# A change to a kernel

A Trainium2 kernel in Tile for eight cores. Each change is traced through the code before it is run; then its result is given, and at the end why.

## The inputs

From the reference program:

~~~python
D_MODEL = 2048
BATCH = 1
SEQ = 512
DEPTH = 2
CHUNK = 64
Q_BLOCK = 128
N_A = DEPTH // 2
N_B = DEPTH - N_A
RWKV_HEAD = 64
RWKV_HEADS = D_MODEL // RWKV_HEAD
DECAY_LORA = max(32, int(round(1.8 * D_MODEL ** 0.5 / 32)) * 32)
AAA_LORA = max(32, int(round(1.8 * D_MODEL ** 0.5 / 32)) * 32)
GN_EPS = 64e-5
DIFF_HEADS = D_MODEL // 256
DIFF_HEAD_DIM = D_MODEL // DIFF_HEADS // 2
SUBLN_EPS = 1e-5
DEEPNORM_ALPHA = (2.0 * DEPTH) ** 0.25
DEEPNORM_BETA = (8.0 * DEPTH) ** -0.25
LN_EPS = 1e-5
kernel_name = "yoco_rwkv7_diffattn_deepnorm"
_drawn_inputs = setup_float32
def setup_float32(seed: int = 0) -> dict:
    key = jax.random.key(0)
    ks = jax.random.split(key, 32)
    C, H, N, dh = D_MODEL, RWKV_HEADS, RWKV_HEAD, DIFF_HEAD_DIM
    f32 = jnp.float32
    nrm = lambda k, shape, s: jax.random.normal(k, shape, f32) * s
    return {
        "x": jax.random.normal(ks[0], (BATCH, SEQ, C), f32),
        "a_mu_proj": jax.random.uniform(ks[1], (N_A, 4, C), f32),
        "a_mu_lora": jax.random.uniform(ks[2], (N_A, 2, C), f32),
        "a_w_in": nrm(ks[3], (N_A, 4, C, C), C ** -0.5),
        "a_w0": jax.random.uniform(ks[4], (N_A, C), f32, -6.0, 0.0),
        "a_w1": nrm(ks[5], (N_A, C, DECAY_LORA), C ** -0.5),
        "a_w2": nrm(ks[6], (N_A, DECAY_LORA, C), 0.1 * DECAY_LORA ** -0.5),
        "a_a0": nrm(ks[7], (N_A, C), 0.5),
        "a_a1": nrm(ks[8], (N_A, C, AAA_LORA), C ** -0.5),
        "a_a2": nrm(ks[9], (N_A, AAA_LORA, C), 0.3 * AAA_LORA ** -0.5),
        "a_k_k": 0.85 + nrm(ks[10], (N_A, C), 0.05),
        "a_k_a": 1.0 + nrm(ks[11], (N_A, C), 0.05),
        "a_r_k": -0.04 + nrm(ks[12], (N_A, H, N), 0.1),
        "a_gn_g": 1.0 + nrm(ks[13], (N_A, C), 0.05),
        "a_gn_b": nrm(ks[14], (N_A, C), 0.01),
        "a_w_out": nrm(ks[15], (N_A, C, C), C ** -0.5 * DEEPNORM_BETA),
        "w_k_shared": nrm(ks[16], (C, C), C ** -0.5),
        "w_v_shared": nrm(ks[17], (C, C), C ** -0.5),
        "b_w_qg": nrm(ks[18], (N_B, C, 2 * C), C ** -0.5),
        "b_lambda": nrm(ks[19], (N_B, 4, dh), 0.1),
        "b_subln_g": 1.0 + nrm(ks[20], (N_B, 2 * dh), 0.05),
        "b_w_out": nrm(ks[21], (N_B, C, C), C ** -0.5 * DEEPNORM_BETA),
        "ln_g": 1.0 + nrm(ks[22], (DEPTH, C), 0.05),
        "ln_b": nrm(ks[23], (DEPTH, C), 0.01),
    }
def setup_float32(seed=0):
    import zlib
    import numpy as np
    out = dict(_drawn_inputs(seed))
    spreads = {}
    factors = {'a_mu_lora': 5.817,
     'a_w1': 8.0,
     'a_w2': 8.0,
     'a_a1': 2.852,
     'a_a2': 2.835,
     'a_k_k': 7.453,
     'a_k_a': 6.206,
     'a_gn_g': 6.546,
     'a_gn_b': 25.435,
     'b_lambda': 8.0,
     'b_subln_g': 8.0,
     'ln_b': 3.693}
    for name, (base, spread) in spreads.items():
        noise = np.random.default_rng([zlib.crc32(name.encode()), seed]).standard_normal(out[name].shape)
        drawn = base * np.exp(spread * noise) if base else spread * noise
        out[name] = __import__('jax').numpy.asarray(drawn.astype(out[name].dtype))
    for name, factor in factors.items():
        out[name] = (out[name] * factor).astype(out[name].dtype)
    return out
def setup_inputs():
    return {k: jnp.asarray(v).astype(jnp.bfloat16) for k, v in setup_float32(0).items()}
~~~

## The kernel

This version passes the check below.

~~~python
import math
from itertools import islice
from contextlib import ExitStack
from concourse import mybir
import concourse.bass as bass
from concourse.masks import make_identity
F = mybir.ActivationFunctionType
A = mybir.AluOpType
X = mybir.AxisListType.X
BF = mybir.dt.bfloat16
F32 = mybir.dt.float32
SYNC = mybir.DependencyInfo(mybir.DependencyClass.Sync, mybir.DependencyReason.DATA)
T = 512
C = 2048
KT = 16
NT = 4
NB = 4
BT = 128
C0 = math.exp(-0.5)
ALPHA = 4.0 ** 0.25
LAM_INIT = 0.8 - 0.6 * math.exp(-0.3)
GN_EPS = 64e-5
SUB_EPS = 1e-5
LN_EPS = 1e-5
def input_shard_spec():
    c = ("core_a", "core_b", "hbm")
    return {
        "a_w_in": (None, None, None, c),
        "a_w0": (None, c),
        "a_w2": (None, None, c),
        "a_a0": (None, c),
        "a_a2": (None, None, c),
        "a_k_k": (None, c),
        "a_k_a": (None, c),
        "a_r_k": (None, c, None),
        "a_gn_g": (None, c),
        "a_gn_b": (None, c),
        "a_w_out": (None, None, c),
        "w_k_shared": (None, c),
        "w_v_shared": (None, c),
        "b_w_out": (None, None, c),
    }
def kernel(tc, ins, outs):
    with ExitStack() as es:
        _body(tc, ins, outs, es)
def _body(tc, ins, outs, es):
    nc = tc.nc
    V, S, G, PE, SP = nc.vector, nc.scalar, nc.gpsimd, nc.tensor, nc.sync
    out = outs[0]
    P = es.enter_context(tc.sbuf_pool(name="per", bufs=1))
    ps = es.enter_context(tc.psum_pool(name="ps", bufs=1))
    def acc(name, shape=(128, 512), dt=F32):
        return ps.tile(list(shape), dt, name=name, tag="acc", bufs=3)
    def sm(name, shape, dt=F32):
        return ps.tile(list(shape), dt, name=name, tag="sm", bufs=5)
    mm = PE.matmul
    pid_sp = SP.partition_id()
    pid_v = V.partition_id()
    pid_g = G.partition_id()
    yb = [P.tile([128, 8, 2, BT], BF, name=f"yb{b}") for b in range(NB)]
    xb = [P.tile([128, 8, 2, BT], BF, name=f"xb{b}") for b in range(NB)]
    hall = P.tile([96, 8, 2, 64], BF, name="hall")
    st1 = [P.tile([128, 8, 2], F32, name=f"st1{t}") for t in range(NT)]
    st2 = [P.tile([128, 8, 2], F32, name=f"st2{t}") for t in range(NT)]
    xflat = [t[:].rearrange("p r m f -> p (r m f)") for t in xb]
    yflat = [t[:].rearrange("p r m f -> p (r m f)") for t in yb]
    shared = [t[:] for t in yb + xb + [hall] + st1 + st2]
    cc = es.enter_context(tc.collective(replica_groups=[list(range(8))], shared_outs=shared, sems=1 + 6 * NT))
    sems = iter(cc.sems)
    def gather(dst, src, pat):
        sem = next(sems)
        n = cc.remote_dma_broadcast_einops(dst, src, remote_sem=sem, repeat=pat)
        cc.wait_inc(sem, n, acquire=[dst])
    er_ = [slice(0, 64), slice(64, 128)]
    S2 = es.enter_context(tc.sbuf_pool(name="s2", bufs=1))
    pa = es.enter_context(ExitStack())
    SA = pa.enter_context(tc.sbuf_pool(name="sa", bufs=1))
    pr = P.tile([96, 128], BF, name="pr")
    S.dma_start(out=pr[0:64, :], in_=ins["a_mu_proj"][0].rearrange("s (k p) -> (s k) p", p=128))
    S.dma_start(out=pr[64:96, :], in_=ins["a_mu_lora"][0].rearrange("s (k p) -> (s k) p", p=128))
    xtm = []
    for q in range(4):
        if q % 2 == 0:
            xs = P.tile([128, 2, NT, 512], BF, name="xs", tag="w", bufs=4)
        t = xs[:, q % 2]
        SP.dma_start(out=t, in_=ins["x"][0, :, q * 512:(q + 1) * 512].rearrange("(t p) c -> p t c", p=128))
        xtm.append(t)
    wts = {}
    def load_w(name, src, pool=P, tag="w", halves=1, after=None):
        t = wts[name] = pool.tile([128, KT, 256], BF, name="w_" + name, tag=tag, bufs=4 if tag == "w" else 1)
        r = src.rearrange("(k p) c -> p k c", p=128)
        n = KT // halves
        def half(i):
            d = SP.dma_start(out=t[:, i * n:(i + 1) * n], in_=r[:, i * n:(i + 1) * n])
            if after is not None:
                tc.add_manual_dep(d.ins, after.ins.name, SYNC, reason="the exchange goes first")
        if halves == 1:
            half(0)
        return half
    half = load_w("k", ins["a_w_in"][0, 1], halves=2)
    half(0)
    w1 = P.tile([128, KT, 2, 96], BF, name="w1")
    SP.dma_start(out=w1[:, :, 0, :], in_=ins["a_w1"][0].rearrange("(k p) c -> p k c", p=128))
    SP.dma_start(out=w1[:, :, 1, :], in_=ins["a_a1"][0].rearrange("(k p) c -> p k c", p=128))
    half(1)
    pl = P.tile([20, 128], BF, name="pl")
    row = lambda n: ins[n][0].rearrange("(a p) -> a p", p=128)
    for i, n in enumerate(["a_w0", "a_a0", "a_k_k", "a_k_a"]):
        SP.dma_start(out=pl[2 * i:2 * i + 2, :], in_=row(n))
    SP.dma_start(out=pl[8:10, :], in_=ins["a_r_k"][0].rearrange("(a h) p -> a (h p)", a=2))
    SP.dma_start(out=pl[10:12, :], in_=row("a_gn_g"))
    SP.dma_start(out=pl[12:14, :], in_=row("a_gn_b"))
    SP.dma_start(out=pl[14:16, :], in_=ins["ln_g"][0, bass.ds(pid_sp * 256, 256)].rearrange("(a p) -> a p", p=128))
    SP.dma_start(out=pl[16:18, :], in_=ins["ln_b"][0, bass.ds(pid_sp * 256, 256)].rearrange("(a p) -> a p", p=128))
    SP.dma_start(out=pl[18:20, :], in_=row("b_subln_g"))
    w2 = P.tile([96, 2, 256], BF, name="w2")
    SP.dma_start(out=w2[:, 0, :], in_=ins["a_w2"][0])
    SP.dma_start(out=w2[:, 1, :], in_=ins["a_a2"][0])
    load_w("r", ins["a_w_in"][0, 0])
    load_w("v", ins["a_w_in"][0, 2])
    idb = P.tile([128, 128], BF, name="idb")
    make_identity(nc, idb[:])
    ida = P.tile([128, 128], BF, name="ida")
    V.tensor_scalar(ida[:], idb[:], ALPHA, None, A.mult)
    blk2 = P.tile([128, 2], BF, name="blk2")
    G.memset(blk2[:], 0.0)
    G.memset(blk2[0:64, 0:1], 1.0)
    G.memset(blk2[64:128, 1:2], 1.0)
    mG = P.tile([128, 2, 2, 2, 64], BF, name="mG")
    mB, mK = mG[:, 0], mG[:, 1]
    mL = P.tile([128, 2, 64], BF, name="mL")
    idc = P.tile([128, 2, 64], BF, name="idc")
    G.memset(mB[:, :, 0, :], -1.0)
    G.memset(mB[:, :, 1, :], 1.0)
    G.memset(mK, 1.0)
    G.memset(mL[:], -1.0)
    G.memset(idc[:], 1.0)
    for r in er_:
        for m in (mB, mK):
            G.affine_select(out=m[r, :, 0, :], in_=m[r, :, 0, :], pattern=[[0, 2], [1, 64]], base=0,
                            channel_multiplier=-1, compare_op=A.is_gt, fill=0.0)
            G.affine_select(out=m[r, :, 1, :], in_=m[r, :, 1, :], pattern=[[0, 2], [1, 64]], base=0,
                            channel_multiplier=-1, compare_op=A.is_ge, fill=0.0)
        G.affine_select(out=mL[r], in_=mL[r], pattern=[[0, 2], [-1, 64]], base=0,
                        channel_multiplier=1, compare_op=A.is_gt, fill=0.0)
        G.affine_select(out=idc[r], in_=idc[r], pattern=[[0, 2], [-1, 64]], base=0,
                        channel_multiplier=1, compare_op=A.is_equal, fill=0.0)
    m65 = SA.tile([128, 8, 65], F32, name="m65")
    G.memset(m65[:], 1.0)
    G.memset(m65[:, :, 0:1], 0.0)
    mu = P.tile([128, 96], F32, name="mu")
    t_ = sm("mups", (128, 96), BF)
    PE.transpose(t_[:], pr[:], idb[0:96, 0:96])
    V.tensor_copy(mu[:], t_[:])
    xT = SA.tile([128, KT, T], BF, name="xT")
    xxT = SA.tile([128, KT, T], BF, name="xxT")
    def xchunk(q):
        for j in range(4):
            k = 4 * q + j
            tp = sm("xtp", (128, T), BF)
            for t in range(NT):
                PE.transpose(tp[:, t * 128:(t + 1) * 128], xtm[q][:, t, j * 128:(j + 1) * 128], idb[:])
            S.copy(xT[:, k, :], tp[:])
            (G if j == 3 else V).tensor_tensor(xxT[:, k, 1:T], xT[:, k, 0:T - 1], xT[:, k, 1:T], A.subtract)
        G.tensor_scalar(xxT[:, 4 * q:4 * q + 4, 0:1], xT[:, 4 * q:4 * q + 4, 0:1], -1.0, None, A.mult)
    cnt = [0]
    res = {}
    def project(name, s):
        pt = res[name] = [acc(f"{name}p{p}") for p in range(2)]
        w = wts[name]
        mxs = []
        def mix():
            k = len(mxs)
            mx = SA.tile([128, T], BF, name="mx", tag="mx", bufs=8)
            mt = SA.tile([128, T], BF, name="mt", tag="mt", bufs=4)
            c_ = mu[:, s * 16 + k:s * 16 + k + 1]
            i = cnt[0] % 8
            cnt[0] += 1
            if (k >= 7) if name == "k" else i in (0, 2, 4, 5, 6):
                S.activation(mt[:], xxT[:, k, :], F.Copy, scale=c_)
            else:
                V.tensor_scalar(mt[:], xxT[:, k, :], c_, None, A.mult)
            (G if i == 7 and name != "k" else V).tensor_tensor(mx[:], xT[:, k, :], mt[:], A.add)
            mxs.append(mx)
        for k in range(KT):
            while len(mxs) < min(k + 4, KT):
                mix()
            for p in range(2):
                mm(pt[p][:], lhsT=w[:, k, p * 128:(p + 1) * 128], rhs=mxs[k][:], start=(k == 0), stop=(k == KT - 1))
            yield
    def run(a, b=None, start=0, ratio=1.0):
        owed = 0.0
        for i, _ in enumerate(a):
            if b is not None and i >= start:
                owed += ratio
                while owed >= 1:
                    owed -= 1
                    next(b, None)
    kg = project("k", 1)
    for q in range(4):
        xchunk(q)
        if q:
            run(islice(kg, 4))
    lx = yflat[0].rearrange("p (k s t) -> p k s t", k=KT, s=2)
    for s in range(2):
        E, pid = ((V, pid_v), (G, pid_g))[s]
        lt = yflat[1 + s][:, 0:1024].rearrange("p (k t) -> p k t", k=KT)
        m_ = mu[:, 64 + 16 * s:80 + 16 * s].unsqueeze(2).broadcast_to([128, KT, 64])
        E.tensor_tensor(lt, xxT[:, :, bass.ds(pid * 64, 64)], m_, A.mult)
        E.tensor_tensor(lx[:, :, s, :], xT[:, :, bass.ds(pid * 64, 64)], lt, A.add)
    run(kg)
    col = P.tile([128, 20], F32, name="col")
    t_ = sm("plps", (128, 20), BF)
    PE.transpose(t_[:], pl[:], idb[0:20, 0:20])
    V.tensor_copy(col[:], t_[:])
    w0h = P.tile([128, 4], F32, name="w0h")
    V.tensor_scalar(w0h[:], col[:, 0:4], 0.5, None, A.mult)
    hka = P.tile([128, 2], F32, name="hka")
    V.tensor_scalar(hka[:], col[:, 6:8], 0.5, None, A.mult)
    omh = P.tile([128, 2], F32, name="omh")
    V.tensor_scalar(omh[:], col[:, 6:8], -0.5, 1.0, A.mult, A.add)
    hp = sm("hp", (96, 2, 64))
    hmine = P.tile([96, 2, 64], BF, name="hmine")
    for s in range(2):
        for k in range(KT):
            mm(hp[:, s, :], lhsT=w1[:, k, s, :], rhs=lx[:, k, s, :], start=(k == 0), stop=(k == KT - 1))
    S.activation(hmine[:, 0, :], hp[:, 0, :], F.Tanh)
    hold = S.copy(hmine[:, 1, :], hp[:, 1, :])
    gather(hall[:], hmine[:], "R p a f -> S p R a f")
    gng = P.tile([128, 256], BF, name="gng")
    SP.dma_start(out=gng[:], in_=ins["a_gn_g"][0:1, :].broadcast_to([128, 256]))
    load_w("g", ins["a_w_in"][0, 3], after=hold)
    lgb = P.tile([128, 2, 256], BF, name="lgb")
    for i, n in enumerate(("ln_g", "ln_b")):
        SP.dma_start(out=lgb[:, i, :], in_=ins[n][1:2, bass.ds(pid_sp * 256, 256)].broadcast_to([128, 256]))
    lmb = P.tile([128, 4, 128], BF, name="lmb")
    SP.dma_start(out=lmb[:].rearrange("p a d -> p (a d)"),
                 in_=ins["b_lambda"][0].rearrange("a d -> (a d)").unsqueeze(0).broadcast_to([128, 512]))
    load_w("o", ins["a_w_out"][0], after=hold)
    load_w("q", ins["b_w_qg"][0, :, bass.ds(pid_sp * 256, 256)], after=hold)
    load_w("kk", ins["w_k_shared"])
    load_w("vv", ins["w_v_shared"])
    xown = P.tile([128, 2, T], BF, name="xown")
    kb = SA.tile([128, 2, T], BF, name="kb", tag="kvb", bufs=1)
    ab = SA.tile([128, 2, T], BF, name="ab")
    k2 = SA.tile([128, 2, T], BF, name="k2")
    AR = S2.tile([128, 2, 2, T], BF, name="AR")
    Bc = S2.tile([128, 2, T], BF, name="Bc")
    Kc = S2.tile([128, 2, T], BF, name="Kc")
    dcol = S2.tile([128, 2, 8], F32, name="dcol")
    St = {c + 1: S2.tile([128, 2, 128], BF, name=f"st{c}") for c in range(7)}
    for c in St:
        G.memset(St[c][:], 0.0)
    Ep = [SA.tile([128, 8, 65], BF, name=f"ep{p}") for p in range(2)]
    r64 = lambda ap: ap.rearrange("q (c t) -> q c t", t=64)
    def kside():
        kp = res["k"]
        kq = SA.tile([128, 2, T], BF, name="kq", tag="c2", bufs=2)
        for p in range(2):
            S.activation(kq[:, p, :], kp[p][:], F.Square, scale=col[:, 4 + p:5 + p])
            S.copy(kb[:, p, :], kp[p][:])
        yield
        ssp = sm("ssp", (128, NT, 2, 2))
        for t in range(NT):
            for p in range(2):
                mm(ssp[:, t, p, :], lhsT=kq[:, p, t * 128:(t + 1) * 128], rhs=blk2[:], start=True, stop=True)
        rs2 = SA.tile([128, NT, 2, 2], F32, name="rs2")
        V.tensor_scalar(rs2[:], ssp[:], 1e-24, None, A.max)
        V.reciprocal(rs2[:], rs2[:])
        rhl = SA.tile([128, 2, NT, 2, 2], BF, name="rhl")
        V.tensor_copy(rhl[:, 0], rs2[:])
        V.tensor_tensor(rhl[:, 1], rs2[:], rhl[:, 0], A.subtract)
        rse = yflat[3].rearrange("q (a t p i c) -> q a t p i c", a=2, t=NT, p=2, i=2)
        for i in range(2):
            (S.copy if i else G.tensor_copy)(rse[:, i].rearrange("q t p i c -> q (t p i) c"),
                   rhl[:, i].rearrange("q t p i -> q (t p i)").unsqueeze(2).broadcast_to([128, 16, 64]))
        yield
        rsb = SA.tile([128, 2, T], BF, name="rsb", tag="c2", bufs=2)
        for p in range(2):
            rp = sm("rp", (128, T))
            for t in range(NT):
                for i in range(2):
                    mm(rp[:, t * 128:(t + 1) * 128], lhsT=rse[:, i, t, p].rearrange("q i c -> q (i c)"), rhs=idb[:],
                       start=(i == 0), stop=(i == 1))
            S.copy(rsb[:, p, :], rp[:])
        yield
        kk = SA.tile([128, 2, T], BF, name="kk")
        kr = SA.tile([128, 2, T], BF, name="kr", tag="c2", bufs=2)
        for p in range(2):
            V.tensor_scalar(kk[:, p, :], kb[:, p, :], col[:, 4 + p:5 + p], None, A.mult)
            V.tensor_tensor(kr[:, p, :], kk[:, p, :], rsb[:, p, :], A.mult)
        yield
        for p in range(2):
            zp = sm("zp", (128, T))
            mm(zp[:], lhsT=w2[:, 0, p * 128:(p + 1) * 128], rhs=hall[:, :, 0, :], start=True, stop=True)
            za = sm("za", (128, T))
            mm(za[:], lhsT=w2[:, 1, p * 128:(p + 1) * 128], rhs=hall[:, :, 1, :], start=True, stop=True)
            u = SA.tile([128, 8, 65], F32, name="u", tag="u", bufs=2)
            G.memset(u[:, :, 0:1], -1.0)
            S.activation(u[:, :, 1:65], zp[:].rearrange("q (c t) -> q c t", t=64), F.Tanh, bias=w0h[:, p:p + 1], scale=0.5)
            at = SA.tile([128, T], BF, name="at", tag="tb", bufs=7)
            S.activation(at[:], za[:], F.Tanh, bias=w0h[:, 2 + p:3 + p], scale=0.5)
            V.tensor_scalar(u[:], u[:], 1.0, None, A.add)
            c_ = SA.tile([128, 8, 65], F32, name="cs", tag="cs", bufs=2)
            V.tensor_tensor_scan(c_[:].rearrange("q c t -> q (c t)"), m65[:].rearrange("q c t -> q (c t)"),
                                 u[:].rearrange("q c t -> q (c t)"), 0.0, A.mult, A.add)
            V.tensor_scalar(ab[:, p, :], at[:], 0.5, 0.5, A.mult, A.add)
            yield
            en = SA.tile([128, 8, 64], BF, name="en", tag="tb", bufs=7)
            S.activation(en[:], c_[:, :, 1:65], F.Exp, scale=0.5 * C0)
            S.activation(Ep[p][:], c_[:], F.Exp, scale=-0.5 * C0)
            S.activation(dcol[:, p, :], c_[:, :, 64], F.Exp, scale=-0.5 * C0)
            km = SA.tile([128, T], BF, name="km", tag="tb", bufs=7)
            S.activation(km[:], at[:], F.Identity, scale=hka[:, p:p + 1], bias=omh[:, p:p + 1])
            t2 = SA.tile([128, T], BF, name="t2", tag="tb", bufs=7)
            V.tensor_tensor(t2[:], kr[:, p, :], ab[:, p, :], A.mult)
            V.tensor_tensor(r64(Bc[:, p, :]), r64(t2[:]), en[:], A.mult)
            V.tensor_tensor(r64(AR[:, p, 0, :]), r64(kk[:, p, :]), Ep[p][:, :, 0:64], A.mult)
            yield
            V.tensor_tensor(k2[:, p, :], kb[:, p, :], km[:], A.mult)
            V.tensor_tensor(r64(Kc[:, p, :]), r64(k2[:, p, :]), en[:], A.mult)
            yield
        V.tensor_copy(xown[:], xT[:, bass.ds(pid_v * 2, 2), :])
        yield
    mp = es.enter_context(ExitStack())
    mp.enter_context(tc.manual_schedule(engines={mybir.EngineType.PE}))
    ks = kside()
    next(ks)
    run(project("r", 0), ks, start=2, ratio=1.0)
    for _ in ks:
        pass
    rb = SA.tile([128, 2, T], BF, name="rb")
    bs = S2.tile([128, NT, 4], F32, name="bs")
    for p in range(2):
        S.copy(rb[:, p, :], res["r"][p][:])
        V.tensor_tensor(r64(AR[:, p, 1, :]), r64(rb[:, p, :]), Ep[p][:, :, 1:65], A.mult)
    tm, gms, nns, pts, txs, Mt, Qt, vc, bv, ws = {}, {}, {}, {}, {}, {}, {}, {}, {}, {}
    def rside():
        rk = SA.tile([128, 2, T], BF, name="rk", tag="c2", bufs=2)
        for p in range(2):
            V.scalar_tensor_tensor(rk[:, p, :], rb[:, p, :], col[:, 8 + p:9 + p], k2[:, p, :], A.mult, A.mult)
        yield
        bsp = sm("bsp", (128, NT, 2, 2))
        for t in range(NT):
            for p in range(2):
                mm(bsp[:, t, p, :], lhsT=rk[:, p, t * 128:(t + 1) * 128], rhs=blk2[:], start=True, stop=True)
        V.tensor_copy(bs[:], bsp[:].rearrange("q t p i -> q t (p i)"))
        yield
    def g1(t, h):
        return gms[t][:, h % 2, 0, h // 2]
    def g2(t, h):
        return gms[t][:, h % 2, 1, h // 2]
    def gramB(t):
        gp_ = [sm(f"gB{i}", (128, 384)) for i in range(2)]
        gb = [g[:, 0:256].rearrange("q (p b c) -> q p b c", p=2, b=2) for g in gp_]
        lp = [g[:, 256:384].rearrange("q (p c) -> q p c", p=2) for g in gp_]
        for p in range(2):
            for e in range(2):
                tk = slice(t * 128 + e * 64, t * 128 + e * 64 + 64)
                for i in range(2):
                    mm(gb[i][er_[e], p], lhsT=Bc[er_[i], p, tk], rhs=AR[er_[i], p, :, tk], start=True, stop=True)
                for i in range(2):
                    mm(lp[i][er_[e], p], lhsT=AR[er_[i], p, 0, tk], rhs=Bc[er_[i], p, tk], start=True, stop=True)
        gm = gms[t] = xflat[t][:, 1024:2048].rearrange("q (i a p b c) -> q i a p b c", i=2, a=2, p=2, b=2)
        N0 = nns[t] = S2.tile([128, 2, 4, 64], BF, name="nn", tag="nn", bufs=9)
        Pt = pts[t] = S2.tile([128, 4, 64], BF, name="pt", tag="pt", bufs=9)
        for i in range(2):
            V.tensor_tensor(gm[:, i, 0], gb[i], mB, A.mult)
            V.tensor_tensor(N0[:, 0, i::2, :], lp[i], mL[:], A.mult)
            G.tensor_tensor(Pt[:, i::2, :], gm[:, i, 0, :, 0, :], idc[:], A.add)
    def gramK(t):
        gp_ = [sm(f"gK{i}", (128, 2, 2, 64)) for i in range(2)]
        for p in range(2):
            for e in range(2):
                tk = slice(t * 128 + e * 64, t * 128 + e * 64 + 64)
                for i in range(2):
                    mm(gp_[i][er_[e], p], lhsT=Kc[er_[i], p, tk], rhs=AR[er_[i], p, :, tk], start=True, stop=True)
        for i in range(2):
            V.tensor_tensor(gms[t][:, i, 1], gp_[i][:], mK, A.mult)
    def tmt(t):
        ts_ = slice(t * 128, (t + 1) * 128)
        tp = sm("tmp", (128, 6, 128), BF)
        for j, src in enumerate((AR[:, 0, 0, ts_], AR[:, 1, 0, ts_], Bc[:, 0, ts_], Bc[:, 1, ts_],
                                 Kc[:, 0, ts_], Kc[:, 1, ts_])):
            PE.transpose(tp[:, j, :], src, idb[:])
        m_ = tm[t] = xflat[t][:, 0:1024].rearrange("p (a c) -> p a c", a=4)
        S.copy(m_[:, 0:3, :].rearrange("q a c -> q (a c)"), tp[:].rearrange("q a c -> q (a c)"))
    def level(lv, t):
        nn, Pt = nns[t], pts[t]
        last = lv == 5
        nt_ = (lambda r, h: nn[r, 1, h, :]) if lv else (lambda r, h: g1(t, h)[r, 0, :])
        if not last:
            np_ = sm("np", (128, 2, 4, 64))
        if lv:
            pp = sm("pp", (128, 4, 64))
        for h in range(4):
            if not last:
                for r in er_:
                    mm(np_[r, 0, h], lhsT=nt_(r, h), rhs=nn[r, 0, h, :], start=True, stop=True)
                if lv < 4:
                    for r in er_:
                        mm(np_[r, 1, h], lhsT=nn[r, 0, h, :], rhs=nt_(r, h), start=True, stop=True)
            if lv:
                for r in er_:
                    mm(pp[r, h], lhsT=nn[r, 0, h, :], rhs=Pt[r, h, :], start=True, stop=True)
        if not last:
            n2 = nns[t] = S2.tile([128, 2, 4, 64], BF, name="nn", tag="nn", bufs=9)
            if lv < 4:
                S.copy(n2[:], np_[:])
            else:
                S.copy(n2[:, 0], np_[:, 0])
        if lv:
            P2 = pts[t] = S2.tile([128, 4, 64], BF, name="pt", tag="pt", bufs=9)
            V.tensor_tensor(P2[:], pp[:], Pt[:], A.add)
    def txA(t):
        tp = sm("txp", (128, 4, 64))
        for h in range(4):
            for r in er_:
                mm(tp[r, h], lhsT=pts[t][r, h, :], rhs=tm[t][r, 0, h * 64:(h + 1) * 64], start=True, stop=True)
        txs[t] = S2.tile([128, 2, 256], BF, name=f"tx{t}")
        S.activation(txs[t][:, 0, :], tp[:].rearrange("q h c -> q (h c)"), F.Copy, scale=-1.0)
    def mq(t):
        Mt[t] = S2.tile([128, 4, 128], BF, name=f"m{t}")
        Qt[t] = S2.tile([128, 2, 128], BF, name=f"q{t}")
        tx = txs[t]
        mqp = [sm("mq", (128, 3, 128)) for e in range(2)]
        for p in range(2):
            pc = slice(p * 128, (p + 1) * 128)
            for e in range(2):
                mm(mqp[e][:, p, :], lhsT=tx[er_[e], 0, pc], rhs=tm[t][er_[e], 1, pc], start=True, stop=True)
        for h in range(4):
            p, i = h // 2, h % 2
            for e in range(2):
                mm(mqp[e][er_[i], 2, p * 64:p * 64 + 64], lhsT=tx[er_[e], 0, h * 64:(h + 1) * 64],
                   rhs=g1(t, h)[er_[e], 1, :], start=True, stop=True)
        for e in range(2):
            V.tensor_tensor(Mt[t][:, 2 * e:2 * e + 2, :], mqp[e][:, 0:2, :], idb[:].unsqueeze(1).broadcast_to([128, 2, 128]), A.add)
            V.tensor_tensor(Qt[t][:, :, er_[e]], mqp[e][:, 2, :].rearrange("q (p c) -> q p c", p=2),
                            AR[:, :, 1, t * 128 + e * 64:t * 128 + e * 64 + 64], A.add)
    def vt(t):
        tp = sm("vtp", (128, 4, 64), BF)
        for p in range(2):
            PE.transpose(tp[:, 2 * p:2 * p + 2, :].rearrange("q h c -> q (h c)"), vb[:, p, t * 128:(t + 1) * 128], idb[:])
        v4 = tm[t][:, 3, :].rearrange("q (h v) -> q h v", h=4)
        S.copy(v4, tp[:])
        mean = S2.tile([128, 4], F32, name="vmean", tag="vmean", bufs=2)
        V.tensor_reduce(mean[:], v4, axis=X, op=A.add)
        mean2 = S2.tile([128, 4], F32, name="vmean2", tag="vmean2", bufs=2)
        V.tensor_scalar(mean2[:], mean[:], 1.0 / 64, None, A.mult)
        vc[t] = S2.tile([128, 4, 64], BF, name=f"vc{t}")
        V.tensor_tensor(vc[t][:], v4, mean2[:].unsqueeze(2).broadcast_to([128, 4, 64]), A.subtract)
        bv[t] = S2.tile([128, 4, 64], BF, name=f"bv{t}")
        G.tensor_tensor(bv[t][:], v4, bs[:, t, :].unsqueeze(2).broadcast_to([128, 4, 64]), A.mult)
    def wv(t):
        wp = sm("wp", (128, 4, 64))
        for h in range(4):
            for r in er_:
                mm(wp[r, h], lhsT=g2(t, h)[r, 0, :], rhs=vc[t][r, h, :], start=True, stop=True)
        ws[t] = S2.tile([128, 4, 64], BF, name="w_", tag="w_", bufs=4)
        S.copy(ws[t][:], wp[:])
    def txW(t):
        tp = sm("twp", (128, 4, 64))
        for h in range(4):
            for r in er_:
                mm(tp[r, h], lhsT=pts[t][r, h, :], rhs=ws[t][r, h, :], start=True, stop=True)
        S.activation(txs[t][:, 1, :], tp[:].rearrange("q h c -> q (h c)"), F.Copy, scale=-1.0)
    def solver(ts, lv0=0):
        for lv in range(lv0, 6):
            for t in ts:
                level(lv, t)
                yield
        for f in (txA, mq):
            for t in ts:
                f(t)
                yield
    def seq(*gs):
        for g in gs:
            yield from g
    def each(ts, *fs):
        for f in fs:
            for t in ts:
                f(t)
                yield
    sv = seq(each([0, 1], gramB, tmt), rside(), each([0, 1], gramK), solver([0, 1]))
    run(project("v", 2), sv, start=6, ratio=1.0)
    mhalf = P.tile([128, 4], F32, name="mhalf")
    G.memset(mhalf[:], -0.5)
    gn8 = P.tile([128, 256], BF, name="gn8")
    V.tensor_scalar(gn8[:], gng[:], 8.0, None, A.mult)
    vb = S2.tile([128, 2, T], BF, name="vb")
    for p in range(2):
        S.copy(vb[:, p, :], res["v"][p][:])
    rest = seq(sv, each([0, 1], vt, wv, txW))
    run(project("g", 3), rest, start=0, ratio=1.4)
    for _ in rest:
        pass
    mp.close()
    sg = P.tile([128, 2, T], BF, name="sg")
    def gate(p):
        gh = S2.tile([128, T], BF, name="gh", tag="gh", bufs=1)
        gt = S2.tile([128, T], BF, name="gt", tag="gt", bufs=1)
        S.activation(gt[:], res["g"][p][:], F.Tanh, scale=0.5)
        S.activation(gh[:], res["g"][p][:], F.Copy, scale=0.5)
        V.scalar_tensor_tensor(sg[:, p, :], gt[:], 1.0, gh[:], A.add, A.mult)
    pa.close()
    SB = es.enter_context(tc.sbuf_pool(name="sbB", bufs=1))
    load_w("gg", ins["b_w_qg"][0, :, bass.ds(pid_sp * 256 + C, 256)], pool=SB, tag="gg")
    load_w("oo", ins["b_w_out"][0], pool=SB, tag="oo")
    ym = [SB.tile([128, 2, BT], BF, name=f"ym{b}") for b in range(NB)]
    stp, yps, ygs = {}, {}, {}
    def pre(t):
        if t % 2 == 0:
            for e in range(2):
                stp[t, e] = stp[t + 1, e] = sm("stp", (128, 2, 2, 128))
        for p in range(2):
            pc = slice(p * 128, (p + 1) * 128)
            for j in range(2):
                for e in range(2):
                    if (t, e) == (3, 1):
                        continue
                    first = t % 2 == 0 and p == 0 and j == 0
                    rhs = (vc[t][er_[e], 2 * p:2 * p + 2, :], txs[t][er_[e], 1, pc])[j]
                    mm(stp[t, e][:, t % 2, p, :], lhsT=tm[t][er_[e], 2 - j, pc], rhs=rhs, start=first, stop=(t == 0 and e == 0 and j == 1),
                       skip_group_check=True)
    def sstep(c):
        t, e = c // 2, c % 2
        sp_ = stp[t, e]
        if c:
            for p in range(2):
                mm(sp_[:, t % 2, p, :], lhsT=Mt[t][:, 2 * e + p, :], rhs=St[c][:, p, :], start=False, stop=True, skip_group_check=True)
        for r in er_:
            V.tensor_tensor(St[c + 1][r, :, r], sp_[r, t % 2, :, r], dcol[r, :, c:c + 1].broadcast_to([64, 2, 64]), A.mult)
    def ybase(t):
        yp = yps[t] = acc("yp", (128, 4, 64))
        for h in range(4):
            for j in range(2):
                for r in er_:
                    mm(yp[r, h], lhsT=(g1, g2)[j](t, h)[r, 1, :], rhs=(txs[t][r, 1, h * 64:(h + 1) * 64], vc[t][r, h, :])[j],
                       start=(h == 0 and j == 0), stop=False, skip_group_check=True)
    def yq(t):
        yp = yps[t]
        for e in range(2):
            if 2 * t + e:
                for p in range(2):
                    mm(yp[er_[e], 2 * p:2 * p + 2], lhsT=Qt[t][:, p, er_[e]], rhs=St[2 * t + e][:, p, :], start=False, stop=True, skip_group_check=True)
    rest3 = seq(each([2, 3], gramB, tmt, vt, gramK), solver([2, 3]), each([2, 3], wv, txW))
    def gn(t):
        for _ in gn_(t):
            pass
    def gn_(t):
        yp = yps[t]
        sq = SB.tile([128, 4, 64], F32, name="ysq", tag="ysq", bufs=2)
        S.activation(sq[:], yp[:], F.Square)
        vr = SB.tile([128, 4], F32, name="vr", tag="vr", bufs=2)
        V.tensor_reduce(vr[:], sq[:], axis=X, op=A.add)
        rst = SB.tile([128, 4], F32, name="rst", tag="rst", bufs=2)
        V.tensor_scalar(vr[:], vr[:], 64.0 * GN_EPS, None, A.add)
        G.tensor_tensor(rst[:], vr[:], mhalf[:], A.pow)
        yield
        yn = SB.tile([128, 4, 64], F32, name="yn", tag="yn", bufs=2)
        V.tensor_tensor(yn[:], yp[:], rst[:].unsqueeze(2).broadcast_to([128, 4, 64]), A.mult)
        ygs[t] = SB.tile([128, 256], BF, name="yg", tag="yg", bufs=2)
        V.tensor_tensor(ygs[t][:], yn[:].rearrange("q h v -> q (h v)"), gn8[:], A.mult)
    def yt(t):
        yt_ = acc("yt", (128, 2, 128))
        for p in range(2):
            mm(yt_[:, p, :], lhsT=ygs[t][:, p * 128:(p + 1) * 128], rhs=idb[:], start=True, stop=False)
            mm(yt_[:, p, :], lhsT=bv[t][:, 2 * p:2 * p + 2, :].rearrange("q h v -> q (h v)"), rhs=idb[:], start=False, stop=True)
        for p in range(2):
            V.scalar_tensor_tensor(ym[t][:, p, :], yt_[:, p, :], col[:, 12 + p:13 + p],
                                   sg[:, p, t * 128:(t + 1) * 128], A.add, A.mult)
        gather(yb[t][:], ym[t][:], "R p a f -> S p R a f")
    kT = SB.tile([128, 2, T], BF, name="kT")
    vB = [SB.tile([128, 256], BF, name=f"vB{t}") for t in range(NT)]
    x1 = [SB.tile([128, 2, BT], BF, name=f"x1{t}") for t in range(NT)]
    om = [SB.tile([128, 2, BT], BF, name=f"om{b}") for b in range(NB)]
    fts, lns = {}, {}
    def outproj(t, w, resid, st):
        fp = acc("fp", (128, 256))
        for k in range(KT):
            mm(fp[:], lhsT=yb[t][:, k // 2, k % 2, :], rhs=wts[w][:, k, :], start=(k == 0), stop=False)
        for m in range(2):
            mm(fp[:, m * 128:(m + 1) * 128], lhsT=resid(m), rhs=ida[:], start=False, stop=(m == 1))
        f_ = fts[t] = SB.tile([128, 256], F32, name="fm", tag="fm", bufs=3)
        fs = SB.tile([128, 2], F32, name="fs", tag="fs", bufs=3)
        fq = SB.tile([128, 256], BF, name="fq", tag="fq", bufs=2)
        S.activation(f_[:], fp[:], F.Copy, accum_out=fs[:, 0:1])
        S.activation(fq[:], fp[:], F.Square, accum_out=fs[:, 1:2])
        gather(st[t][:], fs[:], "R p a -> S p R a")
    def ln_stats(st):
        tot = SB.tile([128, 2], F32, name="tot", tag="tot", bufs=3)
        V.tensor_reduce(tot[:], st[:].rearrange("p r a -> p a r"), axis=X, op=A.add)
        nm = SB.tile([128, 1], F32, name="nm", tag="nm", bufs=3)
        V.tensor_scalar(nm[:], tot[:, 0:1], -1.0 / C, None, A.mult)
        cv = SB.tile([128, 1], F32, name="cv", tag="cv", bufs=3)
        V.scalar_tensor_tensor(cv[:], tot[:, 0:1], nm[:], tot[:, 1:2], A.mult, A.add)
        r_ = SB.tile([128, 1], F32, name="rstd", tag="rstd", bufs=3)
        V.tensor_scalar(cv[:], cv[:], C * LN_EPS, None, A.add)
        G.tensor_tensor(r_[:], cv[:], mhalf[:, 0:1], A.pow)
        return nm, r_
    def L1a(t):
        outproj(t, "o", lambda m: xown[:, m, t * 128:(t + 1) * 128], st1)
    def L1s(t):
        lns[t] = ln_stats(st1[t])
    def L1b(t):
        nm, r_ = lns[t]
        xn = SB.tile([128, 256], BF, name="xn", tag="xn", bufs=2)
        V.tensor_scalar(xn[:], fts[t][:], nm[:], r_[:], A.add, A.mult)
        tp = sm("x1t", (128, 2, 128), BF)
        for m in range(2):
            PE.transpose(tp[:, m, :], xn[:, m * 128:(m + 1) * 128], idb[:])
        for m in range(2):
            V.tensor_scalar(x1[t][:, m, :], tp[:, m, :], g1s[:, m:m + 1], col[:, 16 + m:17 + m], A.mult, A.add)
        gather(xb[t][:], x1[t][:], "R p a f -> S p R a f")
    qs, sgs, sx, ats, ops, sums = {}, {}, {}, {}, {}, {}
    def projc(t, nm, ms=(0, 1)):
        for m in ms:
            pt = acc("pb", (128, BT))
            for k in range(KT):
                mm(pt[:], lhsT=wts[nm][:, k, m * 128:(m + 1) * 128], rhs=xb[t][:, k // 2, k % 2, :], start=(k == 0), stop=(k == KT - 1))
            if nm == "kk":
                S.copy(kT[:, m, t * 128:(t + 1) * 128], pt[:])
            elif nm == "q":
                if m == 0:
                    qs[t] = SB.tile([128, 2, BT], BF, name="q_", tag="q_", bufs=2)
                S.copy(qs[t][:, m, :], pt[:])
            else:
                if m == 0:
                    sgs[t] = SB.tile([128, 2, BT], BF, name="sg_", tag="sg_", bufs=2)
                gt = SB.tile([128, BT], BF, name="gtb", tag="gtb", bufs=2)
                gh = SB.tile([128, BT], BF, name="ghb", tag="ghb", bufs=2)
                S.activation(gt[:], pt[:], F.Tanh, scale=0.5)
                S.activation(gh[:], pt[:], F.Copy, scale=0.5)
                V.scalar_tensor_tensor(sgs[t][:, m, :], gt[:], 1.0, gh[:], A.add, A.mult)
    def projv(t):
        pt = acc("pv", (128, 256))
        for k in range(KT):
            mm(pt[:], lhsT=xb[t][:, k // 2, k % 2, :], rhs=wts["vv"][:, k, :], start=(k == 0), stop=(k == KT - 1))
        S.copy(vB[t][:], pt[:])
    def ATa(t):
        n = (t + 1) * 128
        pe_, sm_ = [], []
        for m in range(2):
            sp_ = sm("sc", (128, n))
            mm(sp_[:], lhsT=qs[t][:, m, :], rhs=kT[:, m, 0:n], start=True, stop=True)
            sc = SB.tile([128, T], F32, name="scs", tag="scs", bufs=2)
            V.scalar_tensor_tensor(sc[:, 0:n], sp_[:], 128.0 ** -0.5, bias[:, T - n:T], A.mult, A.add)
            mx = SB.tile([128, 1], F32, name="mxr", tag="mxr", bufs=2)
            V.tensor_reduce(mx[:], sc[:, 0:n], axis=X, op=A.max, negate=True)
            e_ = SB.tile([128, T], BF, name="pex", tag="pex", bufs=4)
            s_ = SB.tile([128, 1], F32, name="psm", tag="psm", bufs=4)
            S.activation(e_[:, 0:n], sc[:, 0:n], F.Exp, bias=mx[:], accum_out=s_[:])
            pe_.append(e_)
            sm_.append(s_)
        rc = SB.tile([128, 1], F32, name="prc", tag="prc", bufs=2)
        V.reciprocal(rc[:], sm_[1][:])
        c1 = SB.tile([128, 1], F32, name="c1", tag="c1", bufs=2)
        V.scalar_tensor_tensor(c1[:], rc[:], nlam[:], sm_[0][:], A.mult, A.mult)
        at = ats[t] = SB.tile([128, T], BF, name="att", tag="att", bufs=2)
        V.scalar_tensor_tensor(at[:, 0:n], pe_[1][:, 0:n], c1[:], pe_[0][:, 0:n], A.mult, A.add)
        s2 = sums[t] = SB.tile([128, 1], F32, name="s2", tag="s2", bufs=2)
        V.scalar_tensor_tensor(s2[:], sm_[0][:], 256.0 * SUB_EPS, sm_[0][:], A.mult, A.mult)
    def ATt(t):
        at = ats[t]
        tp = sm("atp", (128, t + 1, 128), BF)
        for u_ in range(t + 1):
            PE.transpose(tp[:, u_, :], at[:, u_ * 128:(u_ + 1) * 128], idb[:])
        aT = ats[t] = SB.tile([128, NT, 128], BF, name="aT", tag="aT", bufs=2)
        S.copy(aT[:, 0:t + 1, :], tp[:])
    def ATv(t):
        op = sm("ovp", (128, 256))
        for u_ in range(t + 1):
            mm(op[:], lhsT=ats[t][:, u_, :], rhs=vB[u_][:], start=(u_ == 0), stop=(u_ == t))
        osq = SB.tile([128, 256], BF, name="osq", tag="osq", bufs=2)
        oss = SB.tile([128, 1], F32, name="oss", tag="oss", bufs=2)
        S.activation(osq[:], op[:], F.Square, accum_out=oss[:])
        orr = SB.tile([128, 1], F32, name="orr", tag="orr", bufs=2)
        V.tensor_tensor(oss[:], oss[:], sums[t][:], A.add)
        G.tensor_tensor(orr[:], oss[:], mhalf[:, 0:1], A.pow)
        ops[t] = SB.tile([128, 256], BF, name="on", tag="on", bufs=2)
        V.tensor_scalar(ops[t][:], op[:], orr[:], None, A.mult)
    def ATc(t):
        ot = sm("otp", (128, 2, 128), BF)
        for m in range(2):
            PE.transpose(ot[:, m, :], ops[t][:, m * 128:(m + 1) * 128], idb[:])
        for m in range(2):
            V.scalar_tensor_tensor(om[t][:, m, :], ot[:, m, :], subg[:, m:m + 1], sgs[t][:, m, :], A.mult, A.mult)
        gather(yb[t][:], om[t][:], "R p a f -> S p R a f")
    def FA(t):
        outproj(t, "oo", lambda m: x1[t][:, m, :], st2)
    def FB(t):
        nm, r_ = ln_stats(st2[t])
        xc = SB.tile([128, 256], F32, name="xc", tag="xc", bufs=2)
        V.tensor_scalar(xc[:], fts[t][:], nm[:], None, A.add)
        xg = SB.tile([128, 256], F32, name="xg", tag="xg", bufs=2)
        V.scalar_tensor_tensor(xg[:], xc[:], r_[:], g2s[:], A.mult, A.mult)
        fo = SB.tile([128, 256], BF, name="fo", tag="fo", bufs=2)
        V.tensor_tensor(fo[:], xg[:], lgb[:, 1, :], A.add)
        gather(xflat[t].rearrange("p (r f) -> p r f", r=8), fo[:], "R p f -> S p R f")
        SP.dma_start(out=out[0, t * 128:(t + 1) * 128, :], in_=xflat[t])
    def sv(n):
        for _ in islice(rest3, n):
            pass
    with tc.manual_schedule():
        pre(0)
        pre(1)
        sstep(0)
        gate(0)
        sv(1)
        sstep(1)
        ybase(0)
        yq(0)
        sv(1)
        sstep(2)
        g0 = gn_(0)
        next(g0)
        gate(1)
        sv(1)
        sstep(3)
        next(g0, 0)
        ybase(1)
        yq(1)
        sv(1)
        g1_ = gn_(1)
        next(g1_)
        sv(1)
        yt(0)
        next(g1_, 0)
        sv(2)
        yt(1)
        sv(4)
        L1a(0)
        sv(2)
        L1a(1)
        lpr = SB.tile([128, 2, 128], F32, name="lpr")
        V.tensor_tensor(lpr[:], lmb[:, 0:4:2, :], lmb[:, 1:4:2, :], A.mult)
        lsm = SB.tile([128, 2], F32, name="lsm")
        V.tensor_reduce(lsm[:], lpr[:], axis=X, op=A.add)
        lex = SB.tile([128, 2], F32, name="lex")
        S.activation(lex[:], lsm[:], F.Exp)
        nlam = SB.tile([128, 1], F32, name="nlam")
        V.scalar_tensor_tensor(nlam[:], lex[:, 1:2], -LAM_INIT, lex[:, 0:1], A.add, A.subtract)
        subg = SB.tile([128, 2], F32, name="subg")
        V.tensor_scalar(subg[:], col[:, 18:20], 16.0 * (1.0 - LAM_INIT), None, A.mult)
        g1s = SB.tile([128, 2], F32, name="g1s")
        V.tensor_scalar(g1s[:], col[:, 14:16], math.sqrt(C), None, A.mult)
        g2s = SB.tile([128, 256], F32, name="g2s")
        V.tensor_scalar(g2s[:], lgb[:, 0, :], math.sqrt(C), None, A.mult)
        di = SB.tile([128, T], mybir.dt.int32, name="di")
        G.iota(di[:], pattern=[[-1, T]], base=384, channel_multiplier=1)
        slt = SB.tile([128, 8], F32, name="slt")
        for h in range(8):
            G.memset(slt[:, h:h + 1], -(2.0 ** -(h + 1)))
        slp = SB.tile([128, 1], F32, name="slp")
        V.tensor_copy(slp[:], slt[:, bass.ds(pid_v, 1)])
        df = SB.tile([128, T], F32, name="df")
        V.tensor_scalar(df[:], di[:], slp[:], None, A.mult)
        bias = SB.tile([128, T], F32, name="bias")
        V.scalar_tensor_tensor(bias[:], df[:], -1.0, df[:], A.mult, A.min)
        G.memset(bias[0:64, 448:512], -1e30)
        sv(4)
        L1s(0)
        sv(3)
        L1b(0)
        L1s(1)
        sv(3)
        L1b(1)
        sv(99)
        pre(2)
        pre(3)
        ybase(2)
        sstep(4)
        projc(0, "kk", [0])
        sstep(5)
        projc(0, "kk", [1])
        yq(2)
        sstep(6)
        g2_ = gn_(2)
        next(g2_)
        projc(0, "q", [0])
        ybase(3)
        yq(3)
        next(g2_, 0)
        projc(0, "q", [1])
        g3_ = gn_(3)
        next(g3_)
        yt(2)
        projv(0)
        next(g3_, 0)
        yt(3)
        ATa(0)
        projc(0, "gg")
        L1a(2)
        ATt(0)
        L1a(3)
        ATv(0)
        projc(1, "kk")
        ATc(0)
        L1s(2)
        projc(1, "q")
        L1b(2)
        L1s(3)
        projv(1)
        L1b(3)
        ATa(1)
        projc(1, "gg")
        projc(2, "kk")
        ATt(1)
        projc(2, "q", [0])
        ATv(1)
        projc(2, "q", [1])
        ATa(2)
        ATc(1)
        FA(0)
        projv(2)
        projc(2, "gg", [0])
        FB(0)
        projc(2, "gg", [1])
        ATt(2)
        projc(3, "kk", [0])
        ATv(2)
        projc(3, "kk", [1])
        projc(3, "q")
        ATc(2)
        ATa(3)
        FA(1)
        projv(3)
        FB(1)
        ATt(3)
        projc(3, "gg", [0])
        ATv(3)
        projc(3, "gg", [1])
        ATc(3)
        FA(2)
        FB(2)
        FA(3)
        FB(3)
~~~

## The check

Each version is built for the chip and then run in the instruction-level simulator with its race detector on. The run must end, and the outputs must be finite and agree with the reference within bounds. A version can fail by a data race, a semaphore race, a deadlock, NaN or inf, wrong values, a read of memory that it has not written, or a refusal by the build. The simulator fills memory that was never written with NaN and refuses most reads of bytes that still belong to an earlier tile. Tile gives a tile its slot at its first write; tiles of one tag take their slots in the order in which the code first writes them, while other ready work may be reordered; a deadlock over slots is found when the kernel is built. The race detector takes semaphore waits and drains, with what follows from them, as order. Queue order serves between TensorE's matmuls and transposes, except in the row-tile case below; on another engine it does not order a compute instruction's write after an earlier compute instruction's read, whatever the distance. It also counts as data races, when nothing orders them, two engines on one PSUM bank and 32-partition quadrant, reads included; two matmuls from different row tiles of one tiling mode into one bank and quadrant; and two Pool instructions in which different Q7 cores both read or both write the same 16 partitions, the cores being counted from each operand's start partition. A wait on an engine's compute instruction covers its earlier compute instructions. Most reads of SBUF or PSUM bytes last written under another tensor's name are refused, padding included.

## Change 1, to the kernel above

~~~diff
--- before.py
+++ after.py
@@ -481,32 +481,11 @@
             for t in ts:
                 f(t)
                 yield
-    sv = seq(each([0, 1], gramB, tmt), rside(), each([0, 1], gramK), solver([0, 1]))
-    run(project("v", 2), sv, start=6, ratio=1.0)
     mhalf = P.tile([128, 4], F32, name="mhalf")
     G.memset(mhalf[:], -0.5)
     gn8 = P.tile([128, 256], BF, name="gn8")
     V.tensor_scalar(gn8[:], gng[:], 8.0, None, A.mult)
-    vb = S2.tile([128, 2, T], BF, name="vb")
-    for p in range(2):
-        S.copy(vb[:, p, :], res["v"][p][:])
-    rest = seq(sv, each([0, 1], vt, wv, txW))
-    run(project("g", 3), rest, start=0, ratio=1.4)
-    for _ in rest:
-        pass
-    mp.close()
-    sg = P.tile([128, 2, T], BF, name="sg")
-    def gate(p):
-        gh = S2.tile([128, T], BF, name="gh", tag="gh", bufs=1)
-        gt = S2.tile([128, T], BF, name="gt", tag="gt", bufs=1)
-        S.activation(gt[:], res["g"][p][:], F.Tanh, scale=0.5)
-        S.activation(gh[:], res["g"][p][:], F.Copy, scale=0.5)
-        V.scalar_tensor_tensor(sg[:, p, :], gt[:], 1.0, gh[:], A.add, A.mult)
-    pa.close()
-    SB = es.enter_context(tc.sbuf_pool(name="sbB", bufs=1))
-    load_w("gg", ins["b_w_qg"][0, :, bass.ds(pid_sp * 256 + C, 256)], pool=SB, tag="gg")
-    load_w("oo", ins["b_w_out"][0], pool=SB, tag="oo")
-    ym = [SB.tile([128, 2, BT], BF, name=f"ym{b}") for b in range(NB)]
+    ym = [P.tile([128, 2, BT], BF, name=f"ym{b}") for b in range(NB)]
     stp, yps, ygs = {}, {}, {}
     def pre(t):
         if t % 2 == 0:
@@ -543,23 +522,22 @@
             if 2 * t + e:
                 for p in range(2):
                     mm(yp[er_[e], 2 * p:2 * p + 2], lhsT=Qt[t][:, p, er_[e]], rhs=St[2 * t + e][:, p, :], start=False, stop=True, skip_group_check=True)
-    rest3 = seq(each([2, 3], gramB, tmt, vt, gramK), solver([2, 3]), each([2, 3], wv, txW))
     def gn(t):
         for _ in gn_(t):
             pass
     def gn_(t):
         yp = yps[t]
-        sq = SB.tile([128, 4, 64], F32, name="ysq", tag="ysq", bufs=2)
+        sq = S2.tile([128, 4, 64], F32, name="ysq", tag="ysq", bufs=1)
         S.activation(sq[:], yp[:], F.Square)
-        vr = SB.tile([128, 4], F32, name="vr", tag="vr", bufs=2)
+        vr = S2.tile([128, 4], F32, name="vr", tag="vr", bufs=2)
         V.tensor_reduce(vr[:], sq[:], axis=X, op=A.add)
-        rst = SB.tile([128, 4], F32, name="rst", tag="rst", bufs=2)
+        rst = S2.tile([128, 4], F32, name="rst", tag="rst", bufs=2)
         V.tensor_scalar(vr[:], vr[:], 64.0 * GN_EPS, None, A.add)
         G.tensor_tensor(rst[:], vr[:], mhalf[:], A.pow)
         yield
-        yn = SB.tile([128, 4, 64], F32, name="yn", tag="yn", bufs=2)
+        yn = S2.tile([128, 4, 64], F32, name="yn", tag="yn", bufs=1)
         V.tensor_tensor(yn[:], yp[:], rst[:].unsqueeze(2).broadcast_to([128, 4, 64]), A.mult)
-        ygs[t] = SB.tile([128, 256], BF, name="yg", tag="yg", bufs=2)
+        ygs[t] = S2.tile([128, 256], BF, name="yg", tag="yg", bufs=1)
         V.tensor_tensor(ygs[t][:], yn[:].rearrange("q h v -> q (h v)"), gn8[:], A.mult)
     def yt(t):
         yt_ = acc("yt", (128, 2, 128))
@@ -570,6 +548,44 @@
             V.scalar_tensor_tensor(ym[t][:, p, :], yt_[:, p, :], col[:, 12 + p:13 + p],
                                    sg[:, p, t * 128:(t + 1) * 128], A.add, A.mult)
         gather(yb[t][:], ym[t][:], "R p a f -> S p R a f")
+    sg = P.tile([128, 2, T], BF, name="sg")
+    rs_ = rside()
+    gns = {t: gn_(t) for t in range(NT)}
+    def gn(t):
+        next(gns[t], 0)
+    def units(txt):
+        for u in txt.split():
+            f, *a = u.split(",")
+            a = [int(x) for x in a]
+            if f == "L":
+                level(*a)
+            elif f == "R":
+                next(rs_)
+            else:
+                {"B": gramB, "K": gramK, "T": tmt, "A": txA, "M": mq, "V": vt, "W": wv, "X": txW, "P": pre, "S": sstep,
+                 "Y": ybase, "Q": yq, "N": gn}[f](*a)
+            yield
+    u1 = units("B,0 T,0 B,1 R R L,0,0 T,1 L,1,0 L,0,1 K,0 L,2,0 L,1,1 K,1 L,3,0 L,2,1 L,4,0 L,3,1 L,5,0 "
+               "V,0 L,4,1 A,0 W,0 L,5,1 M,0 V,1 X,0 A,1 P,0 S,0 W,1 M,1 S,1 Y,0 X,1 Q,0 N,0 P,1 N,0")
+    run(project("v", 2), u1, start=6, ratio=1.0)
+    vb = S2.tile([128, 2, T], BF, name="vb")
+    for p in range(2):
+        S.copy(vb[:, p, :], res["v"][p][:])
+    run(project("g", 3), u1, start=0, ratio=1.7)
+    for _ in u1:
+        pass
+    mp.close()
+    gh = S2.tile([128, 2, T], BF, name="gh")
+    gt = S2.tile([128, 2, T], BF, name="gt")
+    def gate(a, b):
+        for p in range(2):
+            S.activation(gt[:, p, a:b], res["g"][p][:, a:b], F.Tanh, scale=0.5)
+            S.activation(gh[:, p, a:b], res["g"][p][:, a:b], F.Copy, scale=0.5)
+        V.scalar_tensor_tensor(sg[:, :, a:b], gt[:, :, a:b], 1.0, gh[:, :, a:b], A.add, A.mult)
+    pa.close()
+    SB = es.enter_context(tc.sbuf_pool(name="sbB", bufs=1))
+    load_w("gg", ins["b_w_qg"][0, :, bass.ds(pid_sp * 256 + C, 256)], pool=SB, tag="gg")
+    load_w("oo", ins["b_w_out"][0], pool=SB, tag="oo")
     kT = SB.tile([128, 2, T], BF, name="kT")
     vB = [SB.tile([128, 256], BF, name=f"vB{t}") for t in range(NT)]
     x1 = [SB.tile([128, 2, BT], BF, name=f"x1{t}") for t in range(NT)]
@@ -701,37 +717,27 @@
     def sv(n):
         for _ in islice(rest3, n):
             pass
+    u2 = units("B,2 T,2 B,3 T,3 L,0,2 V,2 L,0,3 K,2 L,1,2 V,3 L,1,3 K,3 L,2,2 W,2 L,2,3 W,3 L,3,2 L,3,3 L,4,2 L,4,3 L,5,2 "
+               "L,5,3 A,2 A,3 M,2 M,3 X,2 X,3 P,2 P,3")
+    def sv(n):
+        for _ in islice(u2, n):
+            pass
     with tc.manual_schedule():
-        pre(0)
-        pre(1)
-        sstep(0)
-        gate(0)
+        gate(0, 128)
+        yt(0)
+        sstep(2)
         sv(1)
-        sstep(1)
-        ybase(0)
-        yq(0)
-        sv(1)
-        sstep(2)
-        g0 = gn_(0)
-        next(g0)
-        gate(1)
+        ybase(1)
+        yq(1)
+        gn(1)
         sv(1)
         sstep(3)
-        next(g0, 0)
-        ybase(1)
-        yq(1)
+        gate(128, 512)
         sv(1)
-        g1_ = gn_(1)
-        next(g1_)
+        gn(1)
         sv(1)
-        yt(0)
-        next(g1_, 0)
-        sv(2)
+        L1a(0)
         yt(1)
-        sv(4)
-        L1a(0)
-        sv(2)
-        L1a(1)
         lpr = SB.tile([128, 2, 128], F32, name="lpr")
         V.tensor_tensor(lpr[:], lmb[:, 0:4:2, :], lmb[:, 1:4:2, :], A.mult)
         lsm = SB.tile([128, 2], F32, name="lsm")
@@ -758,52 +764,56 @@
         bias = SB.tile([128, T], F32, name="bias")
         V.scalar_tensor_tensor(bias[:], df[:], -1.0, df[:], A.mult, A.min)
         G.memset(bias[0:64, 448:512], -1e30)
-        sv(4)
+        sv(3)
         L1s(0)
         sv(3)
         L1b(0)
+        sv(1)
+        L1a(1)
+        sv(4)
         L1s(1)
         sv(3)
         L1b(1)
+        sv(2)
+        projc(0, "kk", [0])
+        sv(2)
+        projc(0, "kk", [1])
         sv(99)
-        pre(2)
-        pre(3)
         ybase(2)
         sstep(4)
-        projc(0, "kk", [0])
+        projc(0, "q", [0])
         sstep(5)
-        projc(0, "kk", [1])
+        projc(0, "q", [1])
         yq(2)
         sstep(6)
-        g2_ = gn_(2)
-        next(g2_)
-        projc(0, "q", [0])
+        gn(2)
+        projv(0)
         ybase(3)
         yq(3)
-        next(g2_, 0)
-        projc(0, "q", [1])
-        g3_ = gn_(3)
-        next(g3_)
+        gn(2)
+        gn(3)
+        ATa(0)
         yt(2)
-        projv(0)
-        next(g3_, 0)
+        projc(0, "gg", [0])
+        gn(3)
+        projc(0, "gg", [1])
         yt(3)
-        ATa(0)
-        projc(0, "gg")
+        ATt(0)
+        projc(1, "kk")
         L1a(2)
-        ATt(0)
+        ATv(0)
+        projc(1, "q", [0])
         L1a(3)
-        ATv(0)
-        projc(1, "kk")
+        projc(1, "q", [1])
         ATc(0)
         L1s(2)
-        projc(1, "q")
+        projv(1)
         L1b(2)
         L1s(3)
-        projv(1)
+        projc(1, "gg", [0])
         L1b(3)
         ATa(1)
-        projc(1, "gg")
+        projc(1, "gg", [1])
         projc(2, "kk")
         ATt(1)
         projc(2, "q", [0])
~~~

### Trace

1. The hunks, in order.
 - The v and g projections, the `vb` copies, `gate` and `pa.close()` move below the definitions. `ym` goes from `SB` to `P`.
 - `gn_` buffers move to `S2`. `ysq`, `yn` and `yg` get one buffer; `vr` and `rst` keep two.
 - `units`, `u1` and `u2` replace the generators. `pre`, `sstep`, `ybase`, `yq` and `gn` of tile 0, and `pre(1)`, now run during projection g. This touches tags `acc` (3 banks) and `sm` (5).
 - `gate(a, b)` works on column ranges, with `gh` and `gt` of [128,2,512] in `S2`.
 - The manual block is reordered: `yt(0)` comes early, `L1a(0)` precedes `yt(1)`, and `projc(0,"kk")` precedes `sv(99)`.

2. Are names bound before use? `units` builds its table from functions that are all defined above `u1`. `vt` reads `vb`. `run(project("v", 2), u1, start=6, ratio=1.0)` advances ten units: `B,0 T,0 B,1 R R L,0,0 T,1 L,1,0 L,0,1 K,0`. The first `V` unit is the nineteenth, after `vb` is written. The first `sv` still names the removed `rest3`, but the second `sv` replaces it before any call. `rs_` is advanced twice and has two yields. Binding closes.

3. Unit dependencies of `u1` (38 units; 27 fall in projection g, since 16 x 1.7 = 27.2, and the last after it). `L,5,0` precedes `A,0`, which precedes `M,0`. `V,0`, `K,0` and `W,0` precede `X,0`, which precedes `P,0`. `S,0` writes `St[1]`; `S,1` reads `Mt[0]` and `St[1]`; `Q,0` reads `St[1]` and `Qt[0]`. `X,1` precedes `P,1`. `N,0` appears twice, which covers both halves of `gn_`. In `u2`, all of `L,5`, `A`, `M` and `X` precede `P,2` and `P,3`. Every read has its writer.

4. Does the accumulation in `stp` survive `P,1` coming after `S,0` and `S,1`? One tile is 2x2x128 fp32 = 2048 bytes, exactly one bank. The only `first` is at even t, p=0, j=0, so the bank's bits are cleared once per `e`. By the Trainium skill's PSUM page a matmul without the first flag overwrites where the bit is clear and adds where it is set. `S,1` adds to columns of t%2=0; `P,1` then overwrites the untouched t%2=1 columns and adds its second term. The VectorE read in `sstep` shares the bank, but Tile serializes two engines on one bank of a tensor. The values are right.

5. Can three `acc` banks deadlock? `gp0` and `gp1` are live until `gate(128, 512)`. `yp(0)` takes the third bank and its last reader is the second `N,0`, already issued before the manual block. `yt(0)` takes that bank; its reader needs only `sg[:, :, 0:128]`, given by `gate(0, 128)`. `ybase(1)` takes it next, after that read. Then `gate(128, 512)` frees two banks before `L1a(0)`. With slots taken from a free pool this never needs a fourth. Later, `yp(2)` is held across `projc(0,"q")` and `projv(0)`, which alternate over two banks. `yp(3)` makes two held, and `gn(2)` releases one. `yt(2)`, `projc(0,"gg")` and `gn(3)` fit the same way.

6. `sm`, five banks: two `stp` tiles are held from `P,0` to `sstep(3)`. The largest unit beside them takes two (`gramB` or `mq`), giving four. `P,2` takes two again, freed after `sstep(5)` and `sstep(6)`; `ATa` follows. It fits.

7. Single buffers: `ygs[1]` is written by the second `gn(1)`, issued after `yt(0)` has read `ygs[0]`. `ygs[2]` follows `yt(1)`. `ygs[3]` follows `yt(2)`. `ysq` and `yn` are consumed within their own half. No cycle appears.

8. Remote writes: `yt(0)` now comes earlier and fills a peer's `yb[0]`, which held `lx`. A peer reaches it only with `hall` from every core, and `hmine` follows the `lx` matmuls. `xb[0]` is overwritten after a peer's `L1b(0)`, which needs this core's `st1[0]`. That follows `yt(0)`, hence `ybase(0)`, `pre(0)` and the `bv[0]` read. For `xb[1]` the chain runs through `yt(1)` and `L1a(1)`. The `ATc` gather into `yb[t]` needs this core's `xb[t]`, sent after `L1a(t)`. `FB(0)` needs `st2[0]`, after all `projc(0, ...)`. `yb[3]` held `rse`, read long before `yt(3)`. The semaphores remain 1 + 24.

9. `gate`: ScalarE writes `gt` and `gh`, one VectorE instruction reads them, and the ranges 0:128 and 128:512 are disjoint. `yt(0)` reads only the first range of `sg`; `yt(1)` follows the second. Operands are bf16 in SBUF and fp32 in PSUM, legal for both engines.

10. Space while `SA` is open, in bytes. `P`: 85,888 before, plus `ym` 2,048, makes 87,936. `S2`: 44,288, plus `gh` and `gt` 4,096, plus `ysq`, `yn`, `yg`, `vr` and `rst` 2,688, makes 51,072. `SA`: 79,200. The sum is 218,208, against about 212,992 by the Trainium skill's SBUF page (224 KiB less 16 KiB scratch).

11. Does that overrun bind? The sum counts tiles first written after `SA` has closed: `ym` 2,048, `gh` and `gt` 4,096 and `sg` 2,048. Tile gives a slot at the first write, not at the call. Without these the peak is 210,016, which fits by 2,976. If pools reserve every tag for their lifetime, the build would refuse; the printed lines do not show that.

12. Weighing: dependencies, banks, single buffers and remote writes all close. The riskiest new access is `yt(0)` taking the bank of `yp(0)` while both g banks wait for `gate(128, 512)`. It closes on the second `N,0` in `u1` and on `gate(0, 128)`. The remaining danger is a refusal for space, which depends on how late slots are charged. The forecast is a pass, with refusal by the build as the main alternative.

Verdict before the run: it passes the check (chance of passing: 62 in 100).

### Result

The version was refused by the build.

~~~text
ValueError: Not enough space for pool "sa" with 77.34375 kb per partition, max_allocated=0 in MemoryType.SB. There was 72.09375 kb per partition left
Pool allocated at kernel.py:92
~~~

## Trying a fix

Step 10 found the overrun; step 11 wrongly excused it. The printed pool "sa" needs 77.34375 kb with 72.09375 kb left: 5.25 kb, or 5,376 bytes, short. Moving late-used `ym`, `gh` and `gt` into `SB` returns 6,144 bytes while preserving the early tile 0 units.

~~~diff
--- before.py
+++ after.py
@@ -486,5 +486,4 @@
     gn8 = P.tile([128, 256], BF, name="gn8")
     V.tensor_scalar(gn8[:], gng[:], 8.0, None, A.mult)
-    ym = [P.tile([128, 2, BT], BF, name=f"ym{b}") for b in range(NB)]
     stp, yps, ygs = {}, {}, {}
     def pre(t):
@@ -576,6 +575,4 @@
         pass
     mp.close()
-    gh = S2.tile([128, 2, T], BF, name="gh")
-    gt = S2.tile([128, 2, T], BF, name="gt")
     def gate(a, b):
         for p in range(2):
@@ -587,4 +584,7 @@
     load_w("gg", ins["b_w_qg"][0, :, bass.ds(pid_sp * 256 + C, 256)], pool=SB, tag="gg")
     load_w("oo", ins["b_w_out"][0], pool=SB, tag="oo")
+    ym = [SB.tile([128, 2, BT], BF, name=f"ym{b}") for b in range(NB)]
+    gh = SB.tile([128, 2, T], BF, name="gh")
+    gt = SB.tile([128, 2, T], BF, name="gt")
     kT = SB.tile([128, 2, T], BF, name="kT")
     vB = [SB.tile([128, 256], BF, name=f"vB{t}") for t in range(NT)]
~~~

The space left for `sa` becomes 79,968 bytes against 79,200, a margin of 768. `SB` then needs about 67,800 bytes and opens after `SA` closes, so it fits too. `gate` and `yt` are first called after the new definitions. The buffers may now wait for old readers of `SA` bytes, all issued earlier. The main remaining risk is a bank or remote ordering fault that the refusal hid. Chance of passing: 82 in 100.

The patched version passed the check.

The pass confirms that 6,144 bytes returned are enough, that `SB` holds the moved tiles, and that the early tile 0 units hold up; the 768 spare bytes stay a recount, and the patched version was not run on a chip. The patch cures the fault for the check and keeps the change. It gives up separate bytes: first writes of the moved tiles may wait for old readers of `SA` bytes. `sg` could move likewise.

## Why change 1 failed

A pool's size counts every tag it ever uses, however late the tag is first written. While "sa" is open, "per" and "s2" are therefore charged whole. This follows from the message's remainder: added to the 139,008 bytes of those two pools it gives a limit of 212,832, which is 160 below 224 KiB less the 16 KiB scratch. With `ym`, `gh`, `gt` and `sg` uncounted it would come to 204,640, far from that figure.

In the passing kernel "per" is 85,888 bytes and "s2" 46,336, with the old `gh` and `gt` at 2,048 included. With "sa" that is 211,424, so 1,408 spare bytes protected it.

The change adds 6,784: 2,048 for `ym` in `P`, 2,048 more for the doubled `gh` and `gt`, and 2,688 for the `gn_` buffers in `S2`. Less the 1,408 spare, that is exactly the shortfall.

On a chip. The build refuses this version, so no program exists and nothing reaches a chip.

The trace in hindsight. Step 10 had the right sum, and a limit within 160 bytes of the real one. Step 11 then undid it: "The sum counts tiles first written after `SA` has closed". It took the moment at which a tile gets its slot inside a pool for the moment at which the pool's bytes are charged, and subtracted `ym`, `gh`, `gt` and `sg`.

The printed code hints at the opposite: `pa.close()` frees "sa" before `SB` opens, and the old `ym` and `gn_` buffers stood in `SB`. If late tiles in a long-lived pool cost nothing before their first write, those buffers would have had no need of a pool opened after "sa" closed. The alternative that step 11 left open, "If pools reserve every tag for their lifetime, the build would refuse", was the fact. Step 12 repeats the error by calling the overrun only a remaining danger.

The refused build could not test the unit order, the `acc` and `sm` banks or the remote writes of steps 2 to 8. The patched version leaves all of these as the change wrote them, and its pass agrees with those steps.

To carry over. When a change moves or enlarges tiles in a pool that stays open beside a large temporary pool, add every tag of every pool open at that time, in bytes and times its buffers, late-written ones included, and hold the sum at its face value against the space of a partition less the scratch (about 208 KiB).
